# A change to a kernel

A Trainium2 kernel in raw Bass. Each change is traced through the code before it is run; then its result is given, and at the end why.

## The inputs

From the reference program:

~~~python
D_MODEL = 1024
BATCH = 1
SEQ = 512
DEPTH = 1
NSA_HEADS = 8
NSA_GROUPS = 2
HEADS_PER_GROUP = NSA_HEADS // NSA_GROUPS
HEAD_DIM = 64
NSA_WIDTH = NSA_HEADS * HEAD_DIM
KV_WIDTH = NSA_GROUPS * HEAD_DIM
CMP_BLOCK = 32
CMP_STRIDE = 16
CMP_HIDDEN = 256
SEL_BLOCK = 64
SEL_TOPK = 16
WINDOW = 512
Q_BLOCK = 64
ROPE_THETA = 10000.0
FORCED_SCORE = 1.0e4
NEG = -1.0e30
S5_WIDTH = D_MODEL // 2
S5_GROUP = 16
S5_GROUPS = S5_WIDTH // S5_GROUP
S5_STATE = 64
DT_MIN = 1.0e-3
DT_MAX = 1.0e-1
N_BRANCHES = 2
RMS_EPS = 1.0e-6
D_IN = NSA_WIDTH + 6 * KV_WIDTH + 3 * NSA_HEADS + NSA_WIDTH + 2 * S5_WIDTH + N_BRANCHES * D_MODEL
kernel_name = "hybrid_nsa_s5_gated_block"
~~~

The reference program's inputs, by name, type and shape:

~~~text
x: float32 [1, 512, 1024]
norm_g: float32 [1, 1024]
w_in: float32 [1, 1024, 4888]
cmp_pos_k: float32 [1, 32, 64]
cmp_pos_v: float32 [1, 32, 64]
cmp_w1_k: float32 [1, 2048, 256]
cmp_w2_k: float32 [1, 256, 64]
cmp_w1_v: float32 [1, 2048, 256]
cmp_w2_v: float32 [1, 256, 64]
s5_lam_re: float32 [1, 32, 64]
s5_lam_im: float32 [1, 32, 64]
s5_log_dt: float32 [1, 32]
s5_b_re: float32 [1, 32, 64, 16]
s5_b_im: float32 [1, 32, 64, 16]
s5_c_re: float32 [1, 32, 16, 64]
s5_c_im: float32 [1, 32, 16, 64]
s5_d: float32 [1, 512]
w_glu: float32 [1, 512, 512]
b_glu: float32 [1, 512]
w_proj_nsa: float32 [1, 512, 1024]
w_proj_s5: float32 [1, 512, 1024]
w_out: float32 [1, 1024, 1024]
final_g: float32 [1024]
~~~

## The kernel

This version passes the check below. Parts that the changes do not touch are left out, as marked.

~~~python
from contextlib import ExitStack
import concourse.bass as bass
from concourse import mybir
F32 = mybir.dt.float32
F32R = mybir.dt.float32r
ALU = mybir.AluOpType
ACT = mybir.ActivationFunctionType
AX_X = mybir.AxisListType.X
P = 128
T, D = 512, 1024
NT = T // P
KT = D // P
HEADS, GROUPS, DH = 8, 2, 64
HPG = HEADS // GROUPS
NC = 32
S5W = 512
SG, SC, SN = 32, 16, 64
# ... lines 18 to 21 left out
GP = SG // 2
# ... lines 23 to 28 left out
COL = dict(q=0, kc=512, vc=640, ksl=768, vsl=896, kwi=1024, vwi=1152, gl=1280, gn=1304, u=1816, gs=2328,
           mga=2840, mgb=3864)
VAL_N = 2 * P + 3 * HEADS
NRAW, NSPLIT = 3, 2
BLK = 1024
def weight_blocks():
    b = [(f"u{t}", 1) for t in range(4)] + [(f"q{t}", 1) for t in range(4)]
    b += [(n, 1) for n in ("ksl", "kwi", "kc", "vc", "val0", "val1", "val2", "gs0", "gs1")]
    b += [(n, 1) for n in ("gs2", "gs3", "gn0", "gn1", "gn2", "glu0", "gn3", "glu1")]
    for dp in range(4):
        parts = [(f"pb{dp}", 1), (f"mgb{2 * dp}", 1), (f"mgb{2 * dp + 1}", 1)]
        b += parts[1:] + parts[:1] if dp == 0 else parts
        b += [(f"pa{dp}", 1), (f"mga{2 * dp}", 1), (f"mga{2 * dp + 1}", 1)]
# ... lines 42 to 49 stand in the diff
TILE_SETS = ((3,), (0, 1), (2,))
def attention_steps():
    return [(r, b, tiles) for r in range(HPG) for b in range(2) for tiles in TILE_SETS]
def width(tiles):
    return sum(P * (i + 1) for i in tiles)
def tile_offsets(tiles):
    return [(i, width(tiles[:k])) for k, i in enumerate(tiles)]
VAL_KT = [(0, 3), (3, 6), (6, 8)]
FILL = dict(gn1=(1, 4), gn2=(7, 10), glu0=(12, 13), glu1=(15, 16), gn3=(18, 20), glu2=(22, 23), glu3=(24, 25),
            MB0=(26, 27))
FILL_BANK = dict(glu3=0, MB0=1)
def fill_pieces():
    at = {}
    for job, (s0, s1) in FILL.items():
        n = 4 if job[:3] == "glu" else KT
# ... lines 65 to 68 left out
D_TERM_AT, GELU_AT, Z_SPLIT_AT = (4, 5), (5, 6), (6, 7)
LAG = 3
def bank_plan():
    uses, reads, jobs = [0] * 8, [0] * 8, {}
    def use(job, bank, nreads=1, nfills=1):
        before = reads[bank]
# ... lines 75 to 78 left out
    def pj(job, nreads=1, banks=tuple(range(8))):
        use(job, banks[ring[0] % len(banks)], nreads)
        ring[0] += 1
    for kt in range(KT):
# ... lines 83 to 88 left out
    for r in range(2):
        use(f"CT{r}", 3 + r, 3)
# ... lines 91 to 100 left out
    for m, b in enumerate((4, 0, 1, 2)):
# ... lines 102 to 127 left out
    steps = attention_steps()
    NS = len(steps)
# ... lines 130 to 139 left out
        for job in FILL:
# ... lines 141 to 143 left out
    for dp in range(4):
        for kind in ("MB", "B", "A", "MA") if dp == 0 else ("B", "MB", "A", "MA"):
            for d in (2 * dp, 2 * dp + 1):
                if f"{kind}{d}" not in FILL:
# ... lines 148 to 155 left out
def build_program(nc, a, out):
    blocks = weight_blocks()
    block_at = {n: k for k, (n, _) in enumerate(blocks)}
    split_at, k_split = {}, 0
    for n, split in blocks:
        if split:
            split_at[n] = k_split
            k_split += 1
    split_names = [n for n, s in blocks if s]
    steps = attention_steps()
    NS = len(steps)
    pieces = fill_pieces()
    rows_before = [2 * sum(len(t) for _, _, t in steps[:s]) for s in range(NS + 1)]
    J = bank_plan()
    ctx = ExitStack()
    with ctx:
        def sb(name, shape, dt=F32):
            return ctx.enter_context(nc.sbuf_tensor(name, shape, dt))
        def shared(name, size, *sets):
            made = {}
            for tensors in sets:
                with ExitStack() as once:
                    for n, shape, dt in tensors:
                        made[n] = once.enter_context(nc.sbuf_tensor(n, shape, dt))
            sb(name, [P, size])
            return made
        hT_hi = sb("hT_hi", [P, KT, T], F32R)
        hT_lo = sb("hT_lo", [P, KT, T], F32R)
        raw = sb("raw", [P, NRAW, BLK])
        w_hi = sb("w_hi", [P, NSPLIT, BLK], F32R)
        w_lo = sb("w_lo", [P, NSPLIT, BLK], F32R)
        m = shared("room_x", 4096,
                   [("x_sb", [P, NT, D], F32)],
                   [("u_perm", [P, 4, CH, NCH], F32), ("probT", [P, 4, T], F32)],
                   [("below_w1", [P, 4, T], F32), ("w1_even", [P, 2, 4, 256], F32)],
                   [("r_sb", [P, NT, D], F32)])
        x_sb, u_perm, probT, w1_even, r_sb = (m[n] for n in ("x_sb", "u_perm", "probT", "w1_even", "r_sb"))
        qr = sb("qr", [P, HPG, T])
        m = shared("room_q", 2048, [("qn", [P, HPG, T], F32)], [("tmp", [P, 4, T], F32)])
        qn, tmp = m["qn"], m["tmp"]
        sg_nsa = tmp[:, 2:4, :]
        m = shared("room_k", 1024, [("bb", [P, 2, GP, SC], F32)], [("kr", [P, 2, T], F32)], [("gfin", [P, D], F32)])
        bb, kr, gfin = m["bb"], m["kr"], m["gfin"]
        m = shared("room_v", 1024, [("c_nat", [P, 2, 4, SN], F32)],
                   [("v_tok", [P, NT, 2, P], F32)])
# ... lines 201 to 207 stand in the diff
                   [("w1_odd", [P, 2, 4, 256], F32), ("Y_sb", [P, GP, NCH], F32)],
                   [("oT_hi", [P, 4, T], F32R), ("oT_lo", [P, 4, T], F32R)])
        W, pb_sb, k_swap, w1_odd, Y_sb, oT_hi, oT_lo = (
            m[n] for n in ("W", "pb_sb", "k_swap", "w1_odd", "Y_sb", "oT_hi", "oT_lo"))
        m = shared("room_2", 4096,
                   [("b_rows", [P, 2, P, SC], F32)],
                   [("E_re", [P, GP, CH, SC], F32), ("E_nim", [P, GP, CH, SC], F32), ("WT", [P, GP, P], F32)],
                   [("prob", [P, 4, GROUPS, T], F32)],
                   [("m_hi", [P, KT, T], F32R)])
        b_rows, E, WT, prob, m_hi = m["b_rows"], (m["E_re"], m["E_nim"]), m["WT"], m["prob"], m["m_hi"]
        m = shared("room_3", 2 * GP * (RUN + 1) * NRUN,
                   [("X", [P, 2, GP, RUN + 1, NRUN], F32)],
                   [("z_hi", [P, 4, T], F32R), ("z_lo", [P, 4, T], F32R)],
                   [("m_lo", [P, KT, T], F32R)])
        X, z_hi, z_lo, m_lo = m["X"], m["z_hi"], m["z_lo"], m["m_lo"]
        m = shared("room_4", 4096,
                   [("rows", [P, 7, P], F32), ("dt_in", [P, 2], F32)],
                   [("TT", [P, GP, CH, SC], F32), ("below_u", [P, 1024], F32), ("U_sh", [P, GP, NCH], F32)],
                   [("yT", [P, 4, T], F32)],
                   [("f_hi", [P, 4, T], F32R), ("f_lo", [P, 4, T], F32R)])
        par_rows, dt_in = m["rows"], m["dt_in"]
        TT, U_sh, yT, f_hi, f_lo = (m[n] for n in ("TT", "U_sh", "yT", "f_hi", "f_lo"))
        m = shared("room_t", 2048, [("rope", [P, 3, T], F32)], [("z", [P, 4, T], F32)])
        rope, z = m["rope"], m["z"]
        m = shared("room_m", 2048, [("q_swap", [P, HPG, T], F32)], [("sg_s5", [P, 4, T], F32)])
        q_swap, sg_s5 = m["q_swap"], m["sg_s5"]
        m = shared("room_5", 640, [("KR", [P, GP, SC], F32), ("shift", [P, CH - 1, P], F32)],
                   [("hidn", [GROUPS * NC, 2, 256], F32)])
        KR, shift, hidn = m["KR"], m["shift"], m["hidn"]
        m = shared("room_6", 512, [("CS", [P, SG, SC], F32)], [("v_blk", [P, GROUPS, HPG * DH], F32)])
# ... lines 238 to 244 stand in the diff
        d_col, bias_glu = pcol[:, 80:84], pcol[:, 84:88]
        powers_sb = sb("powers", [P, 2 * (CH + RUN + RUN2) * GP])
        pwt = sb("pwt", [P, 2, 2, CH, GP])
        hid = sb("hid", [P, 2, 2, GROUPS * NC])
        w2 = sb("w2", [P, 2, 2, DH])
        kcT = sb("kcT", [P, GROUPS, NC])
        cmask = sb("cmask", [P, 2, NT, NC])
        gate = sb("gate", [P, NT, HEADS, 3])
        nmax_c = sb("nmax_c", [P, NT, HEADS])
        den_c = sb("den_c", [P, NT, HEADS])
        coef_c = sb("coef_c", [P, NT, HEADS])
        nmax = sb("nmax", [P, 4, GROUPS, 2])
        den = sb("den", [P, 4, GROUPS, 2])
        coef = sb("coef", [P, 4, GROUPS, 2])
        g_in = sb("g_in", [P, KT])
        half_bias = sb("half_bias", [P, 4])
        rms = sb("rms", [P, 6, NT])
        ssq4 = sb("ssq4", [P, NT, 4])
# ... lines 263 to 265 left out
        for n, count in (("pw", CH), ("pq", RUN), ("ps", RUN2)):
            first = sum(2 * c * GP for _, c in table_at.values())
# ... lines 268 to 274 left out
        def sem(name):
            return ctx.enter_context(nc.semaphore(name))
        filled = [sem(f"bank{i}_filled") for i in range(8)]
        drained = [sem(f"bank{i}_drained") for i in range(8)]
        x_in = [sem(f"x{i}_in") for i in range(NT)]
        ident_in, consts_in, rows_in, dt_row_in, dt_spread, b_in, c_in, cmp_in, x_again, gfin_in, g_in_loaded = (sem(n) for n in (
            "ident_in", "consts_in", "rows_in", "dt_row_in", "dt_spread", "b_in", "c_in", "cmp_in", "x_again", "gfin_in", "g_in_loaded"))
        raw_full = [sem(f"raw{i}_full") for i in range(NRAW)]
        hi_done, lo_done, part_used = (sem(n) for n in ("w_hi_done", "w_lo_done", "w_part_used"))
        xs3_done = sem("x3_scaled")
        ssq_done, var_done, sqrt_done, xs_done, hhi_done = (sem(n) for n in (
            "ssq_done", "variance_done", "sqrt_done", "x_scaled", "hT_hi_done"))
        dve, act = sem("dve_chain"), sem("act_chain")
        s5_dt, s5_arg, s5_act, bb_built, w_first, w_built, e_built = (sem(n) for n in (
            "s5_dt", "s5_arguments", "s5_functions", "bb_built", "W_first_lag", "W_built", "E_built"))
        u_out, u_in, scan_done, y_out, y_in, yd_done, z_done, z_split = (sem(n) for n in (
            "u_scratch_out", "U_in", "scan_done", "y_scratch_out", "y_in", "y_with_D", "z_done",
            "z_split"))
# ... lines 293 to 300 stand in the diff
        y_ready = [sem(f"out{i}_low_ready") for i in range(NT)]
        y_high_ready = [sem(f"out{i}_high_ready") for i in range(NT)]
        zhi_done, fhi_done = sem("z_hi_done"), sem("f_hi_done")
        kc_zero = sem("kcT_zeroed")
        w1_in, compressed = [sem("w1_even_in"), sem("w1_odd_in")], sem("compressed")
        ohi_done = sem("oT_hi_done")
        inv_done = sem("inverse_root_done")
        u_scr = nc.dram_tensor("u_scratch", (S5W, CH, NCH), F32, kind="Internal").ap()
        y_scr = nc.dram_tensor("y_scratch", (S5W, CH, NCH), F32, kind="Internal").ap()
        w4 = W[:, :, :, :].rearrange("p (q r) e c -> p r q e c", r=2)
        def bk(job):
            return bank[J[job][0]]
        def open_bank(eng, job):
            b, before, _, _ = J[job]
# ... lines 315 to 318 left out
        def wait_fill(eng, job):
            b, _, fills, _ = J[job]
            eng.wait_ge(filled[b], fills)
        def drain(ins, job):
            ins.then_inc(drained[J[job][0]], 1)
        def wait_copied(eng, job):
            b, before, _, _ = J[job]
            eng.wait_ge(drained[b], before + 1)
        def wait_drained(eng, job):
            b, _, _, reads = J[job]
            eng.wait_ge(drained[b], reads)
        def last_job(name):
            base = name.rstrip("0123456789")
            n = name[len(base):]
            if base == "glu":
                return f"glu{2 * int(n) + 1}"
# ... lines 335 to 347 left out
        part_at = {n: k + 1 for k, n in enumerate(n for n, _ in blocks if last_job(n) is None)}
# ... lines 349 to 354 left out
        for k, (n, _) in enumerate(blocks):
# ... lines 356 to 381 left out
        def view(buf, s, dims):
            return buf[:, s, 0:dims[0] * dims[1]].rearrange("p (k n) -> p k n", n=dims[1])
        def wdims(name):
            return block_source(name)[1]
        def split_views(name):
            dims = wdims(name)
            if name == "wo3_1":
                return [f[:, 0:2, :].rearrange("p a t -> p (a t)").rearrange("p (k n) -> p k n", n=dims[1]) for f in (f_hi, f_lo)]
            return [view(w, slot(name), dims) for w in (w_hi, w_lo)]
# ... lines 391 to 393 left out
        def _(sp):
# ... lines 395 to 400 left out
            def u_from_scratch():
                sp.wait_ge(u_out, 64)
                by_pos = u_scr.rearrange("(q r c) s k -> r s c q k", r=2, c=SC)
                for par in range(2):
                    for e in range(CH):
                        row = SN * par + SC * e
                        sp.dma_start(U_sh[row:row + SC], by_pos[par, CH - 1 - e]).then_inc(u_in, 16)
            def y_through_scratch():
# ... lines 409 to 411 left out
                for par in range(2):
                    for j in range(CH):
                        for h in range(2):
                            row = SN * (par if h == 0 else 1 - par) + SC * j
                            gps = slice(GP // 2 * h, GP // 2 * h + GP // 2)
                            sp.dma_start(by_pos[par, j][:, gps], Y_sb[row:row + SC, gps]).then_inc(y_out, 16)
# ... lines 418 to 450 left out
            for k, (name, split) in enumerate(blocks):
# ... lines 452 to 455 left out
                if k >= NRAW:
                    before, was_split = blocks[k - NRAW]
                    if was_split:
                        sp.wait_ge(lo_done, split_at[before] + 1)
                    else:
                        wait_used(sp, before)
                src, dims = block_source(name)
                dst, full = view(raw, k % NRAW, dims), raw_full[k % NRAW]
# ... lines 464 to 466 left out
                elif name[:2] == "gn" or name[0] == "q":
                    c = COL[name[:-1]] + DH * int(name[-1])
                    w = a["w_in"][0].rearrange("(kt p) n -> p kt n", p=P)
                    for g in range(GROUPS):
                        sp.dma_start(dst[:, :, DH * g:DH * g + DH],
                                     w[:, :, c + HPG * DH * g:c + HPG * DH * g + DH]).then_inc(full, 16)
                elif name[:2] == "pa":
                    c = 256 * int(name[2])
                    for g in range(GROUPS):
                        w = a["w_proj_nsa"][0, HPG * DH * g:HPG * DH * g + HPG * DH, c:c + 256]
# ... lines 477 to 481 left out
                if name in ("ksl", "vc", "gs3", "gn0"):
                    compression_weights(("ksl", "vc", "gs3", "gn0").index(name))
                if name == "q3":
                    u_from_scratch()
                if name == "gn3":
                    y_through_scratch()
                if name == "pb1":
                    sp.wait_ge(oT_split, 4)
# ... lines 490 to 496 left out
            sp.wait_ge(stored, 2 * 16 * NT)
        @block.gpsimd
        def _(pl):
            pl.wait_ge(dt_row_in, 16)
            nc.gpsimd.tensor_copy(par_rows[0:GP, 2, :].rearrange("p (r n) -> p r n", r=2),
                                  dt_in[0:GP, :].unsqueeze(2).broadcast_to((GP, 2, SN))).then_inc(dt_spread, 1)
            nc.gpsimd.memset(flat_k[:, :, :, NC - 1:NC], 0.0).then_inc(flat_zero, 1)
            nc.gpsimd.memset(kcT[:, :, :], 0.0).then_inc(kc_zero, 1)
            nc.gpsimd.memset(flat_v[:, :, :, NC - 1:NC], 0.0).then_inc(flat_zero, 1)
            def low_part(lo, whole, hi, tiles, ready, signal):
                for t in tiles:
# ... lines 508 to 532 stand in the diff
            ac.dma_start(g_in[:, :], a["norm_g"][0].rearrange("(k p) -> p k", p=P)).then_inc(g_in_loaded, 16)
            def split_hi(j):
                name = split_names[j]
                dims, k = wdims(name), block_at[name]
                ac.wait_ge(raw_full[k % NRAW], raw_count[name])
                if name == "wo3_1":
                    wait_fill(ac, "B7")
                elif j >= NSPLIT:
                    wait_used(ac, split_names[j - NSPLIT])
                nc.scalar.activation(split_views(name)[0], view(raw, k % NRAW, dims), ACT.Copy)\
                    .then_inc(hi_done, 1)
            def after(name):
                if split_at[name] + NSPLIT < len(split_names):
                    split_hi(split_at[name] + NSPLIT)
            def evacuate(job, dst, src, func=ACT.Copy, **kw):
                wait_fill(ac, job)
                drain(nc.scalar.activation(dst, src, func, **kw), job)
            ac.wait_ge(ident_in, 16)
            nc.scalar.activation(rms[:, 5, 0:2], ident[:, 0:2], ACT.Sqrt)
            def square(i):
                ac.wait_ge(x_in[i], 16)
                junk = (qr, qn)[i // 2][:, 2 * (i % 2):2 * (i % 2) + 2, :].rearrange("p a b -> p (a b)")
                nc.scalar.activation(junk, x_sb[:, i, :], ACT.Square, accum_out=rms[:, 0, i:i + 1]).then_inc(ssq_done, 1)
            def root(m):
                two = slice(2 * m, 2 * m + 2)
                ac.wait_ge(var_done, m + 1)
# ... lines 559 to 565 left out
            ac.wait_ge(inv_done, 2)
            nc.scalar.activation(x_sb[:, 3, :], x_sb[:, 3, :], ACT.Copy, scale=rms[:, 3, 3:4]).then_inc(xs3_done, 1)
            ac.wait_ge(g_in_loaded, 16)
            for kt in range(KT):
                wait_fill(ac, f"xT{kt}")
# ... lines 571 to 573 left out
            wait_drained(ac, "PAR")
            nc.scalar.activation(s5p[:, 0, :], pcol[:, 2 * GP:3 * GP], ACT.Exp).then_inc(s5_dt, 1)
            ac.wait_ge(s5_arg, 1)
# ... lines 577 to 579 left out
            for t in range(4):
                evacuate(f"u{t}", u_perm[:, t].rearrange("p s (j m) -> p s j m", m=NRUN),
                         bk(f"u{t}")[:, :].rearrange("p (m j s) -> p s j m", s=CH, j=RUN))
                after(f"u{t}")
            ac.wait_ge(bb_built, 2)
# ... lines 585 to 592 left out
            def copy_out(job, swap, scale):
                wait_fill(ac, job)
# ... lines 595 to 614 left out
            ac.wait_ge(consts_in, 16 * 4)
            ac.wait_ge(w_built, 8)
# ... lines 617 to 632 left out
            for k in range(2):
                evacuate(f"TT{k}", TT[:, :, 2 * k:2 * k + 2, :].rearrange("p g j c -> p j g c"),
                         bk(f"TT{k}")[:, :].rearrange("p (j g c) -> p j g c", j=2, c=SC))
# ... lines 636 to 638 left out
            for i in range(NT):
                if i == NT - 1:
                    after("val2")
                evacuate(f"V{i}", v_tok[:, i].rearrange("p b c -> p (b c)"), bk(f"V{i}")[:, 0:2 * P])
                evacuate(f"V{i}", gate[:, i].rearrange("p h b -> p (h b)"), bk(f"V{i}")[:, 2 * P:VAL_N], ACT.Tanh, scale=0.5)
            ac.wait_ge(kr_done, 2)
            def gate_s5(t):
                evacuate(f"gs{t}", sg_s5[:, t, :], bk(f"gs{t}")[:, :], ACT.Silu)
# ... lines 647 to 649 left out
            for r, n in enumerate(("HK", "HV")):
                evacuate("H", hidn[:, r, :], bk("H")[SN * r:SN * r + SN, 0:256], ACT.Gelu_apprx_tanh)
            evacuate("HT", hid[:, :, :, :].rearrange("p r h n -> p (r h n)"), bk("HT")[:, 0:256])
            ac.wait_ge(kc_zero, 1)
            for g in range(GROUPS):
                rows = slice(DH * g, DH * g + DH)
                evacuate("KCMP", kcT[rows, g, :], bk("KCMP")[rows, 0:NC])
            for t in (2, 3):
                gate_s5(t)
            def cmp_exp(m):
                ac.wait_ge(cs_done, m + 1)
                e = e_cmp[:, 2 * m:2 * m + 2]
                nc.scalar.activation(e, e, ACT.Exp, scale=-1.0).then_inc(ce_done, 1)
            def copy_y(m):
                gp = GP // 2 * (m % 2) + m // 2 * 2
                evacuate(f"Y{m}", Y_sb[:, gp:gp + 2, :].rearrange("p a b -> p (a b)"), bk(f"Y{m}")[:, 0:2 * NCH])
            for m in range(4):
                copy_y(m)
            cmp_exp(0)
            for m in range(4, 8):
                copy_y(m)
            cmp_exp(1)
            for g in range(GROUPS):
                evacuate(f"PET{g}", peT[:, g].rearrange("p i q -> p (i q)"), bk(f"PET{g}")[:, :])
            tanh_user = [None]
            def tanh_free(user):
                if tanh_user[0]:
                    wait_drained(ac, tanh_user[0])
                tanh_user[0] = user
            def fill_part(job):
                kind, t = job[:-1], int(job[-1])
                wait_fill(ac, job)
                tanh_free(job)
                bias = half_bias[:, t:t + 1] if kind == "glu" else 0.0
                nc.scalar.activation(tmp[:, 0, :], bk(job)[:, :], ACT.Tanh, scale=0.5, bias=bias).then_inc(th_done, 1)
                if kind != "glu":
# ... lines 686 to 702 stand in the diff
                        for k, (i, c) in enumerate(tile_offsets(steps[s][2])):
                            pi = prob[:, s % 4, g, c:c + P * (i + 1)]
                            nc.scalar.activation(pi, pi, ACT.Exp, scale=-1.0, bias=nmax[:, s % 4, g, k:k + 1],
                                                 accum_out=den[:, s % 4, g, k:k + 1]).then_inc(e_done, 1)
                if s in GELU_AT:
                    for t in two_tiles(s, GELU_AT):
                        ac.wait_ge(yd_done, t + 1)
                        nc.scalar.activation(z[:, t, :].rearrange("p (m j s) -> p s j m", s=CH, j=RUN),
                                             yT[:, t, :].rearrange("p (s j m) -> p s j m", j=RUN, m=NRUN),
                                             ACT.Gelu_apprx_tanh).then_inc(z_done, 1)
                if s in pieces and s == FILL[pieces[s][0]][1] and pieces[s][0] != "MB0":
                    fill_part(pieces[s][0])
            for dp in range(4):
                for kind, user in (("MB", "B"), ("MA", "A")):
                    for d in (2 * dp, 2 * dp + 1):
# ... lines 718 to 720 left out
                        wait_fill(ac, f"{kind}{d}")
# ... lines 722 to 724 left out
                        drain(nc.scalar.activation(tmp[:, 0, :], bk(f"{kind}{d}")[:, :], ACT.Tanh, scale=0.5), f"{kind}{d}")
                        if not gate_first:
                            after(f"mg{user.lower()}{d}")
                        elif d % 2:
                            after("pb0")
            nc.scalar.activation(rms[:, 5, 2:4], ident[:, 0:2], ACT.Sqrt)
# ... lines 731 to 735 left out
            for i in range(NT):
                ac.wait_ge(r_done, i + 1)
# ... lines 738 to 740 left out
            for i in range(NT):
                ac.wait_ge(r_done, NT + 1 + i // 2)
                square(1, i, slice(512, 768))
            for i in range(NT):
                ac.wait_ge(r_done, NT + 3 + i)
                square(2, i, slice(768, 1024))
                ac.wait_ge(fin_var, i + 1)
                nc.scalar.activation(rms[:, 2, i:i + 1], rms[:, 1, i:i + 1], ACT.Sqrt).then_inc(fin_sqrt, 1)
                ac.wait_ge(root_done, i + 1)
# ... lines 750 to 752 left out
        def _(pe):
            def mm3(dst, w, x, first, last):
                nc.tensor.matmul(dst, w[0], x[1], start=first, stop=False, skip_group_check=True)
                nc.tensor.matmul(dst, w[1], x[0], start=False, stop=False, skip_group_check=True)
                return nc.tensor.matmul(dst, w[0], x[0], start=False, stop=last, skip_group_check=True)
            def weights(name):
                pe.wait_ge(lo_done, split_at[name] + 1)
# ... lines 760 to 786 left out
            for i in range(NT):
                if i < 3:
                    pe.wait_ge(xs_done, i + 1)
# ... lines 790 to 834 left out
            for g in range(SG):
                gp, par = g // 2, g % 2
                ins = nc.tensor.matmul(bk("KR")[SN * par:SN * par + SN, SC * gp:SC * gp + SC],
                                       W[:, g].rearrange("p e c -> p (e c)"), CS[:, g, :], start=True, stop=True,
                                       skip_group_check=True)
# ... lines 840 to 867 left out
            for k in range(2):
                open_bank(pe, f"TT{k}")
                for jj in range(2):
                    j = 2 * k + jj
                    down = shift[:, j, :] if j < CH - 1 else ident[:, :]
                    ins = nc.tensor.matmul(bk(f"TT{k}")[:, 256 * jj:256 * jj + 256], down,
                                           KR[:, :, :].rearrange("p g c -> p (g c)"), start=True, stop=True,
                                           skip_group_check=True)
# ... lines 876 to 928 left out
            for half in range(2):
                for g in range(GROUPS):
                    ins = nc.tensor.matmul(bk("KCMP")[DH * g:DH * g + DH, 0:NC], w2[:, 0, half, :],
                                           hid[:, 0, half, NC * g:NC * g + NC], start=(half == 0), stop=(half == 1),
                                           skip_group_check=True)
# ... lines 934 to 946 left out
            for m in range(2):
                open_bank(pe, f"SCC{m}")
                for ii in range(2):
                    i = 2 * m + ii
                    for r in range(HPG):
                        c = (ii * HPG + r) * GROUPS * NC
                        ins = nc.tensor.matmul(bk(f"SCC{m}")[:, c:c + GROUPS * NC], qn[:, r, P * i:P * i + P],
                                               kcT[:, :, :].rearrange("p g c -> p (g c)"), start=True, stop=True,
                                               skip_group_check=True)
# ... lines 956 to 960 left out
            pe.wait_ge(e_built, 4)
            for n in range(4):
                for h in range(2):
                    open_bank(pe, f"Y{2 * n + h}")
                for k in range(2):
                    quads = []
                    for h in range(2):
                        for par in range(2):
                            to = SN * (par if h == 0 else 1 - par)
                            quads.append((h, par, GP // 2 * h + 2 * n + k, slice(SN * par, SN * par + SN),
                                          bk(f"Y{2 * n + h}")[to:to + SN, NCH * k:NCH * k + NCH]))
                    for h, par, gp, rows, dst in quads:
                        nc.tensor.matmul(dst, TT[rows, gp].rearrange("p j c -> p (j c)"), U_sh[rows, gp, :],
                                         start=True, stop=False, skip_group_check=True)
                    for ri in range(2):
                        for h, par, gp, rows, dst in quads:
                            ins = nc.tensor.matmul(dst, E[ri][rows, gp].rearrange("p j c -> p (j c)"),
                                                   X[rows, ri, gp, 0:RUN, :].rearrange("p j m -> p (j m)"), start=False, stop=(ri == 1),
                                                   skip_group_check=True)
# ... lines 980 to 982 left out
            pe.wait_ge(cm_done, 1)
            for g in range(GROUPS):
                four_transposes(f"PET{g}", [e_cmp[:, i, HPG * g:HPG * g + HPG, :].rearrange("p h c -> p (h c)")
                                            for i in range(NT)])
            wait_drained(pe, "VCMP")
            def scores(s):
                r, b, tiles = steps[s]
                for g in range(GROUPS):
                    open_bank(pe, f"S{g}_{s}")
                for i, c in tile_offsets(tiles):
                    n = P * (i + 1)
                    for g in range(GROUPS):
                        rows = slice(DH * g, DH * g + DH)
                        ins = nc.tensor.matmul(bk(f"S{g}_{s}")[:, c:c + n], qr[rows, r, P * i:P * i + P],
                                               kr[rows, b, 0:n], start=True, stop=True, skip_group_check=True)
                        if i == tiles[-1]:
                            fill(ins, f"S{g}_{s}")
            def blocks_of(tiles):
                return [(kt, [(i, c) for i, c in tile_offsets(tiles) if i >= kt]) for kt in range(tiles[-1] + 1)]
            def transposes(w):
# ... lines 1003 to 1015 stand in the diff
                r, b, tiles = steps[w]
                o = bk(f"O{r}")
                if w % 6 == 0:
                    open_bank(pe, f"O{r}")
                    for g in range(GROUPS):
                        wait_drained(pe, f"PET{g}")
                        nc.tensor.matmul(o[DH * g:DH * g + DH, :], v_blk[:, g, DH * r:DH * r + DH],
                                         peT[:, g].rearrange("p i q -> p (i q)"), start=True, stop=False, skip_group_check=True)
                for g in range(GROUPS):
                    wait_drained(pe, f"PT{g}_{w}")
                col = 0
                for kt, at in blocks_of(tiles):
                    n = P * len(at)
                    for g in range(GROUPS):
                        ins = nc.tensor.matmul(o[DH * g:DH * g + DH, P * at[0][0]:P * at[0][0] + n],
                                               v_tok[:, kt, b, DH * g:DH * g + DH], probT[:, 2 * (w % 2) + g, col:col + n],
                                               start=False, stop=(kt == tiles[-1]), skip_group_check=True)
                        if kt == tiles[-1]:
                            ins.then_inc(pv_done, 1)
                    col += n
            pe.wait_ge(qr_done, HPG)
# ... lines 1037 to 1039 left out
            for s in range(NS + LAG + 1):
                w = s - LAG
                if s < NS:
                    scores(s)
                if 0 <= w < NS:
                    transposes(w)
                if s in pieces:
                    job, k0, k1 = pieces[s]
# ... lines 1048 to 1050 left out
                    elif kind == "glu":
                        pe.wait_ge(z_split, 4)
                        half_block(job, f"glu{t // 2}", (z_hi, z_lo), P * (t % 2), (k0, k1))
# ... lines 1054 to 1057 left out
            for dp in range(4):
                if dp == 0:
                    channel_major("MB1", "mgb1")
                pe.wait_ge(f_split, 4)
                for d in (2 * dp, 2 * dp + 1):
                    half_block(f"B{d}", f"pb{dp}", (f_hi, f_lo), P * (d % 2))
# ... lines 1064 to 1066 left out
                pe.wait_ge(oT_split, 4)
# ... lines 1068 to 1110 left out
        def _(ve):
            V = nc.vector
            chain = [0]
            def link(ins):
                chain[0] += 1
                ins.then_inc(dve, 1)
                ve.wait_ge(dve, chain[0])
# ... lines 1118 to 1135 left out
            for m in range(2):
# ... lines 1137 to 1139 left out
                for i in (0, 1) if m == 0 else (2,):
                    V.tensor_scalar(x_sb[:, i, :], x_sb[:, i, :], rms[:, 3, i:i + 1], None, MUL).then_inc(xs_done, 1)
            ve.wait_ge(g_in_loaded, 16)
            for kt in range(KT):
                ve.wait_ge(hhi_done, kt + 1)
                drain(V.scalar_tensor_tensor(out=hT_lo[:, kt, :], in0=bk(f"xT{kt}")[:, :], scalar=g_in[:, kt:kt + 1],
                                             in1=hT_hi[:, kt, :].bitcast(F32), op0=MUL, op1=SUB), f"xT{kt}")
            wait_fill(ve, "PAR")
            drain(V.tensor_copy(pcol[:, :], bk("PAR")[:, 0:88]), "PAR")
# ... lines 1149 to 1184 left out
            for o, (z0, z1), op in ((bb[:, 0], (ZRE, ZIM), SUB), (bb[:, 1], (ZIM, ZRE), ADD)):
                drain(V.tensor_tensor(ta, b_re, per_channel(z0), MUL), "B")
                ins = V.tensor_tensor(tb, b_im, per_channel(z1), MUL)
                drain(ins, "B")
# ... lines 1189 to 1205 left out
            def products(table, n, re, im, cross, qs):
                shape = (P, GP // 2, n, SC)
                size = GP // 2 * n * SC
                pr, pi = (table[:, r, 0:n, qs].rearrange("p k q -> p q k").unsqueeze(3).broadcast_to(shape) for r in range(2))
# ... lines 1210 to 1215 left out
            for r in range(2):
                wait_fill(ve, f"CT{r}")
                sign = (1.0, -1.0)[r]
                cv = bk(f"CT{r}")[0:SN, :]
                drain(V.tensor_scalar(CS[SN * r:SN * r + SN].rearrange("p g c -> p (g c)"), cv, sign, None, MUL), f"CT{r}")
                cv = cv.rearrange("p (q r c) -> p r q c", r=2, c=SC)
                for par in range(2):
                    drain(V.tensor_scalar(CT[SN * par:SN * par + SN, r], cv[:, par], sign, None, MUL), f"CT{r}")
# ... lines 1224 to 1231 left out
            def build_e(cross, h):
                pa, pb = products(pw_sb, CH, CT[:, 0], CT[:, 1], cross, halves[h])
                V.tensor_tensor(E[int(cross)][:, halves[h]], pa, pb, SUB if cross else ADD).then_inc(e_built, 1)
                ve.wait_ge(e_built, 2 * int(cross) + h + 1)
            ve.wait_ge(consts_in, 16 * 4)
            def rotate(n, job, dst, swap, sine, cos, done, count):
# ... lines 1238 to 1242 left out
                drain(V.tensor_tensor(dst, bk(job)[:, :], cos, MUL), job)
                wait_drained(ve, job)
                V.tensor_tensor(dst, dst, sx_a[:, :], ADD).then_inc(done, 1)
                ve.wait_ge(done, count)
# ... lines 1247 to 1250 left out
            def flatten(r):
                job, flat = (("kc", flat_k), ("vc", flat_v))[r]
                wait_fill(ve, job)
                for jp in range(2):
                    to = slice(DH * jp, DH * jp + DH)
                    for g in range(GROUPS):
                        src = bk(job)[DH * g:DH * g + DH, :].rearrange("p (n k j) -> p j k n", k=8, j=2)
                        for kh in range(2):
                            ins = V.tensor_tensor(flat[to, 8 * kh:8 * kh + 8, g, 0:NC - 1], src[:, jp, :, kh:kh + NC - 1],
                                                  pos[to, r, 8 * kh:8 * kh + 8].unsqueeze(2).broadcast_to((DH, 8, NC - 1)),
                                                  ADD)
                            drain(ins, job)
# ... lines 1263 to 1288 left out
            def carry_in(dst, src, power, shape, done=None):
# ... lines 1290 to 1292 left out
                for r, (s0, s1), op in ((0, (src[0], src[1]), SUB), (1, (src[1], src[0]), ADD)):
# ... lines 1294 to 1297 left out
                    if r and done is not None:
                        last.then_inc(done, 1)
# ... lines 1300 to 1333 left out
            V.tensor_scalar(gate[:, :, :, :], gate[:, :, :, :], 1.0, None, ADD).then_inc(gate_done, 1)
            ve.wait_ge(vz_done, 1)
            wait_fill(ve, "VCMP")
            for r in range(HPG):
                rows = slice(NC * r, NC * r + NC)
                drain(V.tensor_copy(v_blk[rows, :, DH * r:DH * r + DH],
                                    bk("VCMP")[rows, 0:GROUPS * DH].rearrange("p (g d) -> p g d", g=GROUPS)), "VCMP")
            wait_fill(ve, "H")
            for m in range(2):
                job = f"SCC{m}"
                wait_fill(ve, job)
                for ii in range(2):
                    i = 2 * m + ii
                    src = bk(job)[:, 256 * ii:256 * ii + 256].rearrange("p (r g c) -> p g r c", g=GROUPS, c=NC)
                    drain(V.tensor_tensor(e_cmp[:, i].rearrange("p (g r) c -> p g r c", g=GROUPS), src,
                                          cmask[:, 1, i].unsqueeze(1).unsqueeze(1).broadcast_to((P, GROUPS, HPG, NC)), ADD), job)
                wait_drained(ve, job)
                tiles = slice(2 * m, 2 * m + 2)
                e, low = e_cmp[:, tiles], nmax_c[:, tiles]
                link(V.tensor_reduce(low, e, AX_X, ALU.min))
                V.tensor_tensor(e, e, low.unsqueeze(3).broadcast_to((P, 2, HEADS, NC)), SUB).then_inc(cs_done, 1)
            for m in range(2):
                tiles = slice(2 * m, 2 * m + 2)
                e = e_cmp[:, tiles]
                ve.wait_ge(ce_done, m + 1)
                tt(e, e, cmask[:, 0, tiles].unsqueeze(2).broadcast_to((P, 2, HEADS, NC)), MUL)
                link(V.tensor_reduce(den_c[:, tiles], e, AX_X, ALU.add))
            ve.wait_ge(gate_done, 1)
            ts(den_c[:, :, :], den_c[:, :, :], 1.0e-30, None, ALU.max)
            link(V.reciprocal(coef_c[:, :, :], den_c[:, :, :]))
            tt(coef_c[:, :, :], coef_c[:, :, :], gate[:, :, :, 0], MUL)
            V.tensor_tensor(e_cmp[:, :, :, :], e_cmp[:, :, :, :],
                            coef_c[:, :, :].unsqueeze(3).broadcast_to((P, NT, HEADS, NC)), MUL).then_inc(cm_done, 1)
            def fill_part(n, job):
                kind, t = job[:-1], int(job[-1])
                ve.wait_ge(th_done, n + 1)
                if job == "glu0":
                    ve.wait_ge(z_split, 4)
                if kind == "glu":
                    drain(V.scalar_tensor_tensor(out=z[:, t, :], in0=tmp[:, 0, :], scalar=1.0, in1=z[:, t, :],
# ... lines 1374 to 1377 left out
                    V.tensor_copy(f_hi[:, t, :], z[:, t, :]).then_inc(fhi_done, 1)
                else:
                    drain(V.scalar_tensor_tensor(out=sg_nsa[:, t % 2, :], in0=tmp[:, 0, :], scalar=1.0, in1=bk(job)[:, :],
                                                 op0=ADD, op1=MUL), job)
            def gate_pair(c):
                job = f"O{c}"
                ve.wait_ge(pv_done, 12 * (c + 1))
                wait_drained(ve, f"gn{c}")
                if c > 0:
                    ve.wait_ge(oT_split, c)
                drain(V.tensor_tensor(tmp[:, 1, :], bk(job)[:, :], sg_nsa[:, c % 2, :], MUL), job)
                wait_drained(ve, job)
                V.tensor_copy(oT_hi[:, c, :], tmp[:, 1, :]).then_inc(ohi_done, 1)
            for m in range(8):
                wait_fill(ve, f"Y{m}")
            ve.wait_ge(kr_done, 2)
            fill_part(0, "gn0")
            fills = 1
            def masked(s, g):
                job = f"S{g}_{s}"
                wait_fill(ve, job)
                for k, (i, c) in enumerate(tile_offsets(steps[s][2])):
# ... lines 1400 to 1425 stand in the diff
                    fill_part(fills, pieces[s - 1][0])
                    fills += 1
# ... lines 1428 to 1437 stand in the diff
                        V.scalar_tensor_tensor(out=yT[:, t, :], in0=u_perm[:, t].rearrange("p s k -> p (s k)"),
                                               scalar=d_col[:, t:t + 1], in1=yT[:, t, :], op0=MUL, op1=ADD)\
                         .then_inc(yd_done, 1)
                if s in Z_SPLIT_AT:
                    for t in two_tiles(s, Z_SPLIT_AT):
                        ve.wait_ge(z_done, t + 1)
                        V.tensor_copy(z_hi[:, t, :], z[:, t, :]).then_inc(zhi_done, 1)
            gate_pair(HEADS // 2 - 1)
            ve.wait_ge(oT_split, HEADS // 2)
            for dp in range(4):
                for d in (2 * dp, 2 * dp + 1):
                    wait_drained(ve, f"MB{d}")
                    wait_fill(ve, f"B{d}")
                    drain(V.scalar_tensor_tensor(out=tmp[:, 1 + d % 2, :], in0=tmp[:, 0, :], scalar=1.0,
                                                 in1=bk(f"B{d}")[:, :], op0=ADD, op1=MUL), f"B{d}")
                for d in (2 * dp, 2 * dp + 1):
                    wait_drained(ve, f"MA{d}")
                    wait_fill(ve, f"A{d}")
                    drain(V.scalar_tensor_tensor(out=tmp[:, 3, :], in0=tmp[:, 0, :], scalar=1.0,
# ... lines 1457 to 1459 left out
                    tt(tmp[:, 3, :], tmp[:, 3, :], tmp[:, 1 + d % 2, :], ADD)
                    link(V.tensor_copy(m_hi[:, d, :], tmp[:, 3, :]))
                    V.tensor_tensor(m_lo[:, d, :], tmp[:, 3, :], m_hi[:, d, :].bitcast(F32), SUB).then_inc(m_split, 1)
# ... lines 1463 to 1465 left out
            def residual(job, tiles, cols):
                wait_fill(ve, job)
                n, width = tiles.stop - tiles.start, cols.stop - cols.start
                r2 = r_sb[:, tiles, cols]
                V.scalar_tensor_tensor(out=r2, in0=bk(job)[:, 0:n * width].rearrange("p (i c) -> p i c", i=n), scalar=0.125,
                                       in1=r2, op0=MUL, op1=ADD).then_inc(r_done, 1)
            def times_gain(tiles, cols):
                r = r_sb[:, tiles, cols]
                n, width = tiles.stop - tiles.start, cols.stop - cols.start
                V.tensor_tensor(r, r, gfin[:, cols].unsqueeze(1).broadcast_to((P, n, width)), MUL).then_inc(rg_done, 1)
# ... lines 1476 to 1484 left out
            for i in range(NT):
                residual(f"W3_{i}", slice(i, i + 1), slice(768, 1024))
                ve.wait_ge(fin_sq, 2 * NT + i + 1)
                link(V.tensor_reduce(rms[:, 0, i:i + 1], ssq4[:, i:i + 1, 0:3], AX_X, ALU.add))
# ... lines 1489 to 1531 left out
~~~

## The check

Each version is built for the chip and then run in the instruction-level simulator with its race detector on. The run must end, and the outputs must be finite and agree with the reference within bounds. A version can fail by a data race, a semaphore race, a deadlock, NaN or inf, wrong values, a read of memory that it has not written, or a refusal by the build. The simulator fills memory that was never written with NaN and refuses most reads of bytes that still belong to an earlier tile.

## Change 1, to the kernel above

~~~diff
--- before.py
+++ after.py
@@ -42,8 +42,6 @@
     b += [(f"wa{n}", 1) for n in range(4)]
     b += [(f"wo{q}_{h}", 1) for q in (2, 3) for h in range(2)]
     return b
-F_LOW_AFTER = ["gn3", "glu1", "mgb0", "mgb1"]
-O_LOW_AFTER = ["gn3", "glu1", "mgb0", "pb0"]
 def two_tiles(step, steps):
     k = steps.index(step)
     return 2 * k, 2 * k + 1
@@ -201,7 +199,9 @@
         c_nat, v_tok = m["c_nat"], m["v_tok"]
         m = shared("room_flat", 2048,
                    [("flat_k", [P, 16, GROUPS, NC], F32), ("flat_v", [P, 16, GROUPS, NC], F32)],
-                   [("peT", [P, GROUPS, NT, P], F32), ("e_cmp", [P, NT, HEADS, NC], F32)])
+                   [("peT", [P, GROUPS, NT, P], F32), ("e_cmp", [P, NT, HEADS, NC], F32)],
+                   [("below_diag", [P, GROUPS, NT, P], F32), ("diag_a", [P, GROUPS, 2, P], F32), ("diag_b", [P, GROUPS, 2, P], F32)])
+        diag = [m["diag_a"], m["diag_b"]]
         flat_k, flat_v, peT, e_cmp = (m[n] for n in ("flat_k", "flat_v", "peT", "e_cmp"))
         m = shared("room_1", 4096,
                    [("W", [P, SG, CH, SC], F32), ("pb_sb", [P, 512], F32), ("k_swap", [P, 2, T], F32)],
@@ -238,7 +238,9 @@
         CS, v_blk = m["CS"], m["v_blk"]
         causal = sb("causal", [P, T])
         ident = sb("ident", [P, P])
-        CT = sb("CT", [P, 2, GP, SC])
+        m = shared("room_c", 512, [("CT", [P, 2, GP, SC], F32)], [("diag_c", [P, GROUPS, 2, P], F32)])
+        CT = m["CT"]
+        diag.append(m["diag_c"])
         s5p = sb("s5p", [P, 15, GP])
         pcol = sb("pcol", [P, 88])
         pos = pcol[:, 48:80].rearrange("p (r k) -> p r k", r=2)
@@ -293,8 +295,8 @@
         halves_swapped, sin_set = sem("halves_swapped"), sem("sine_in_psum")
         qr_done, kr_done, gate_done, flat_zero, vz_done = (sem(n) for n in (
             "q_roped", "k_roped", "gates_done", "flat_zeroed", "v_blk_zeroed"))
-        cs_done, ce_done, cm_done, e_done, p_done, pv_done = (sem(n) for n in (
-            "cmp_shifted", "cmp_exp", "cmp_masked", "exp_done", "prob_done", "pv_done"))
+        cs_done, ce_done, cm_done, e_done, coef_done, diag_done, pv_done = (sem(n) for n in (
+            "cmp_shifted", "cmp_exp", "cmp_masked", "exp_done", "coef_done", "diagonals_done", "pv_done"))
         bias_done, th_done, f_split, oT_split, m_split, r_done, fin_sq, fin_var, fin_sqrt, rg_done, root_done, stored = (sem(n) for n in (
             "half_bias_done", "tanh_done", "f_split", "oT_split", "merged_split", "residual_done", "final_squares", "final_variance",
             "final_sqrt", "times_gain", "final_root", "stored"))
@@ -508,25 +510,57 @@
                     pl.wait_ge(ready, t + 1)
                     nc.gpsimd.tensor_tensor(lo[:, t, :], whole[:, t, :], hi[:, t, :].bitcast(F32),
                                             ALU.subtract).then_inc(signal, 1)
-            for j, name in enumerate(split_names):
-                if j == 0:
-                    pl.wait_ge(xs_done, NT - 1)
+            def weights_low(name):
+                j = split_at[name]
                 pl.wait_ge(hi_done, j + 1)
                 hi, lo = split_views(name)
                 nc.gpsimd.tensor_tensor(lo, view(raw, block_at[name] % NRAW, wdims(name)), hi.bitcast(F32),
                                         ALU.subtract).then_inc(lo_done, 1)
-                if name == "glu0":
-                    low_part(z_lo, z, z_hi, range(4), zhi_done, z_split)
-                if name in O_LOW_AFTER:
-                    c = O_LOW_AFTER.index(name)
-                    pl.wait_ge(ohi_done, c + 1)
-                    nc.gpsimd.tensor_tensor(oT_lo[:, c, :], tmp[:, 1, :], oT_hi[:, c, :].bitcast(F32),
-                                            ALU.subtract).then_inc(oT_split, 1)
-                if name in F_LOW_AFTER:
-                    low_part(f_lo, z, f_hi, [F_LOW_AFTER.index(name)], fhi_done, f_split)
+            def heads_low(c):
+                pl.wait_ge(ohi_done, c + 1)
+                nc.gpsimd.tensor_tensor(oT_lo[:, c, :], tmp[:, 1, :], oT_hi[:, c, :].bitcast(F32),
+                                        ALU.subtract).then_inc(oT_split, 1)
+            def diagonals(w):
+                r, b, tiles = steps[w]
+                if w >= 3:
+                    wait_fill(pl, f"PT1_{w - 3}")
+                pl.wait_ge(coef_done, w + 1)
+                for g in range(GROUPS):
+                    for k, i in enumerate(tiles):
+                        nc.gpsimd.tensor_scalar(diag[w % 3][:, g, k, :], ident[:, :], coef[:, w % 4, g, k:k + 1],
+                                                gate[:, i, HPG * g + r, 1 + b:2 + b], ALU.mult, ALU.mult).then_inc(diag_done, 1)
+            pl.wait_ge(xs_done, NT - 1)
+            first_in_attention = split_at["gn2"]
+            for name in split_names[:first_in_attention]:
+                weights_low(name)
                 if name == "val0":
                     wait_fill(pl, "KR")
                     nc.gpsimd.memset(v_blk[:, :, :], 0.0).then_inc(vz_done, 1)
+            done = first_in_attention
+            wait_fill(pl, "PET1")
+            pl.wait_ge(e_built, 4)
+            pl.wait_ge(gate_done, 1)
+            for s in range(NS + LAG + 1):
+                if 1 <= s <= NS:
+                    diagonals(s - 1)
+                if s == 0:
+                    weights_low("gn2")
+                    done += 1
+                if s - 1 in pieces and s - 1 == FILL[pieces[s - 1][0]][1]:
+                    job = pieces[s - 1][0]
+                    if job[:2] == "gn" or job in ("glu1", "glu3"):
+                        weights_low(split_names[done])
+                        done += 1
+                if s - 1 in Z_SPLIT_AT:
+                    low_part(z_lo, z, z_hi, two_tiles(s - 1, Z_SPLIT_AT), zhi_done, z_split)
+                for t in range(4):
+                    if s - 2 == FILL[f"glu{t}"][1]:
+                        low_part(f_lo, z, f_hi, [t], fhi_done, f_split)
+                if s >= 11 and s % 6 == 5:
+                    heads_low((s - 11) // 6)
+            heads_low(HEADS // 2 - 1)
+            for name in split_names[done:]:
+                weights_low(name)
         @block.scalar
         def _(ac):
             ac.dma_start(ident[:, :], a["ident"]).then_inc(ident_in, 16)
@@ -686,17 +720,9 @@
                     after(job)
                 elif t % 2:
                     after(f"glu{t // 2}")
-            def copy_probs(w):
-                n = width(steps[w][2])
-                if w >= 2:
-                    ac.wait_ge(pv_done, 2 * (w - 1))
-                evacuate(f"PT1_{w}", probT[:, 2 * (w % 2) + 1, 0:n], bk(f"PT1_{w}")[:, 0:n])
             ac.wait_ge(bias_done, 1)
             fill_part("gn0")
             for s in range(NS + LAG + 1):
-                w = s - LAG
-                if 0 <= w < NS:
-                    copy_probs(w)
                 if s < NS:
                     for g in range(GROUPS):
                         wait_drained(ac, f"S{g}_{s}")
@@ -1003,13 +1029,13 @@
                 tiles = steps[w][2]
                 for g in range(GROUPS):
                     job = f"PT{g}_{w}"
-                    pe.wait_ge(p_done, rows_before[w] + len(tiles) * (g + 1))
+                    pe.wait_ge(diag_done, rows_before[w] + len(tiles) * (g + 1))
                     open_bank(pe, job)
                     col = 0
                     for kt, at in blocks_of(tiles):
                         for i, c in at:
-                            ins = nc.tensor.transpose(bk(job)[:, col:col + P], prob[:, w % 4, g, c + P * kt:c + P * kt + P],
-                                                      ident[:, :])
+                            ins = nc.tensor.matmul(bk(job)[:, col:col + P], prob[:, w % 4, g, c + P * kt:c + P * kt + P],
+                                                   diag[w % 3][:, g, tiles.index(i), :], start=True, stop=True, skip_group_check=True)
                             col += P
                     fill(ins, job)
             def weighted_values(w):
@@ -1400,26 +1426,20 @@
                     n = P * (i + 1)
                     drain(V.tensor_tensor_reduce(prob[:, s % 4, g, c:c + n], bk(job)[:, c:c + n], causal[:, T - n:T], 1.0,
                                                  3.0e38, ADD, ALU.min, nmax[:, s % 4, g, k:k + 1]), job)
-            def copy_probs(w):
+            def copy_probs(w, g):
                 n = width(steps[w][2])
-                wait_fill(ve, f"PT0_{w}")
+                wait_fill(ve, f"PT{g}_{w}")
                 if w >= 2:
                     ve.wait_ge(pv_done, 2 * (w - 1))
-                drain(V.tensor_copy(probT[:, 2 * (w % 2), 0:n], bk(f"PT0_{w}")[:, 0:n]), f"PT0_{w}")
-            def normalise(s):
-                r, b, tiles = steps[s]
+                drain(V.tensor_copy(probT[:, 2 * (w % 2) + g, 0:n], bk(f"PT{g}_{w}")[:, 0:n]), f"PT{g}_{w}")
+            def coefficients(s):
                 ve.wait_ge(e_done, rows_before[s + 1])
-                n = len(tiles)
-                link(V.reciprocal(coef[:, s % 4, :, 0:n], den[:, s % 4, :, 0:n]))
-                for g in range(GROUPS):
-                    for k, (i, c) in enumerate(tile_offsets(tiles)):
-                        pi = prob[:, s % 4, g, c:c + P * (i + 1)]
-                        V.tensor_scalar(pi, pi, coef[:, s % 4, g, k:k + 1], gate[:, i, HPG * g + r, 1 + b:2 + b], MUL, MUL)\
-                         .then_inc(p_done, 1)
+                n = len(steps[s][2])
+                V.reciprocal(coef[:, s % 4, :, 0:n], den[:, s % 4, :, 0:n]).then_inc(coef_done, 1)
             for s in range(NS + LAG + 1):
                 w = s - LAG
                 if 0 <= w < NS:
-                    copy_probs(w)
+                    copy_probs(w, 0)
                 if s >= 10 and s % 6 == 4:
                     gate_pair((s - 10) // 6)
                 if s - 1 in pieces and s - 1 == FILL[pieces[s - 1][0]][1] and pieces[s - 1][0] != "MB0":
@@ -1428,10 +1448,13 @@
                 if s < NS:
                     if s >= 4:
                         wait_fill(ve, f"PT1_{s - 4}")
-                    for g in range(GROUPS):
-                        masked(s, g)
+                    masked(s, 0)
                 if 1 <= s <= NS:
-                    normalise(s - 1)
+                    coefficients(s - 1)
+                if 0 <= w < NS:
+                    copy_probs(w, 1)
+                if s < NS:
+                    masked(s, 1)
                 if s in D_TERM_AT:
                     ve.wait_ge(y_in, 16)
                     for t in two_tiles(s, D_TERM_AT):
~~~

### Trace

1. Hunks in order.
 - `F_LOW_AFTER` and `O_LOW_AFTER` are removed.
 - `room_flat` gains a third set: `below_diag` (1024 floats), `diag_a` and `diag_b` (512 each).
 - `CT` moves into `room_c` (512 floats) beside `diag_c`.
 - Semaphore `p_done` is replaced by `coef_done` and `diag_done`.
 - The Pool stream is rewritten: `weights_low`, `heads_low`, `diagonals`, and a loop over s = 0..27.
 - ACT loses its `copy_probs` of PT1.
 - PE replaces each transpose of `prob` by a matmul against `diag[w % 3]`.
 - DVE copies both PT0 and PT1, loses `normalise`, gains `coefficients`, and splits `masked` into g=0 and g=1.

2. Room sizes. `flat_k` and `flat_v` are 16*2*32 = 1024 floats each. `peT` is 2*4*128 = 1024 and `e_cmp` is 4*8*32 = 1024. `below_diag` covers exactly `peT`, so `diag_a` and `diag_b` lie at 1024..2047, over `e_cmp` and not over `peT`. `CT` is 2*16*16 = 512 and `diag_c` is 2*2*128 = 512. There is no growth, and `peT`, still read by `weighted_values` at w%6==0, is untouched.

3. Can Pool overwrite `e_cmp` or `CT` while they are live? The final write of `e_cmp` increments `cm_done`; PE waits for that and reads all of `e_cmp` in PET0 and PET1. Pool has `wait_fill(pl, "PET1")`. The Trainium skill's TensorE page says matmuls start and complete in program order, so PET0 is covered. The printed `CT` readers are the `build_e` products. They precede the `tensor_tensor` that increments `e_built`, and Pool waits for 4, the last of `2*cross + h + 1`. Other `CT` readers, if any, are in left-out lines.

4. Meaning of the matmul. Output = lhsT.T @ rhs, with lhsT = prob[q, k block] and rhs = diag[q, q]. That gives out[k, q] = prob[q, k] * coef[q] * gate[q], the old normalised transpose. Off-diagonal entries are `ident` zeros times finite numbers, and every prob block read has kt <= i, inside the width written by `masked`. The exponential is at most 1, so no inf meets a zero. Operands are F32 in SBUF, output is 128 fp32 columns, and each block is its own start/stop matmul in disjoint columns. Nothing accumulates, so cleared bits in the bank do no harm. `tiles.index(i)` is 0 or 1, within the diag dimension 2.

5. Pool `tensor_scalar`. Input is `ident` in SBUF, both scalars are [P,1] fp32 in SBUF, and output is SBUF; no PSUM operand. Who orders the load of `ident`? ACT has `ac.wait_ge(ident_in, 16)` ahead of its splits, and Pool waits on `hi_done`. `gate` is closed by `gate_done`, `coef` by `coef_done`.

6. Counts. Steps cycle through tile sets of sizes 1, 2, 1. `rows_before` is 0, 2, 6, 8. For w=1 Pool adds 4 increments to the 2 present, g=0 first. PE waits for 2+2=4, then 2+4=6. For w=23: rows_before[23]=62, and the waits are 63 and 64. They match. `coef_done` gets one increment per step, reaching 24 at DVE s=24, which satisfies `diagonals(23)`.

7. PE now reads `prob` as ACT left it. The chain is `e_done` rows_before[s+1] at DVE, then `coef_done`, Pool, `diag_done`, PE. It closes transitively.

8. Reuse of slots.
 - `diag[w%3]` is rewritten after PT1_{w-3} fills, PE's last reader.
 - `prob[s%4]` is rewritten after `wait_fill(ve, PT1_{s-4})`; `masked(s, 1)` comes after the same wait.
 - `coef[s%4]` is rewritten at DVE s+1, after that wait at s, and PT1_{s-4} required `diag_done` of s-4, so Pool has finished reading.
 - `den[s%4]`: the reciprocal no longer uses `link`. ACT's rewrite follows the drained S banks of s. DVE reached those through PT1_{s-4}, which depended on `coef_done` of s-4. The missing self-wait leaves no hazard: no DVE instruction reads `coef` afterwards, and the DVE's own rewrite of `coef` four steps later follows that wait on PT1_{s-4}, which depended on `coef_done` of s-4.
 - `probT` rows for g=1 use the same `pv_done` 2*(w-1) as before.

9. Weights order on Pool. `gn2` is handled at s=0. At s=5 (gn1 ended at 4) comes glu0; s=11, gn3; s=17, block glu1; s=21, mgb0; s=26, mgb1. ACT issues the high halves before its loop (gn2) and at s=4, 10, 16, 20, 25: the same order, one step earlier. PE needs gn2 at 7, glu0 at 12, gn3 at 18, glu1 at 22, mgb0 at 26, and mgb1 after the loop. Each is ready. SP's raw slots: glu1 waits for gn2 low, mgb0 for glu0 low, mgb1 for gn3 low, pb0 for glu1 low; none is late.
 Could moving gn2 behind PET1 stall the prologue? Its high half follows `fill_part("gn0")`, already behind ACT's PET copies, so no.

10. Other low parts. z: DVE writes high tiles at s=6 and 7, Pool consumes pairs at s=7 and 8, and PE waits for 4 at s=12. f: DVE steps 14, 17, 24, 26; Pool steps 15, 18, 25, 27, in order t=0..3. Heads: DVE `gate_pair` at 10, 16, 22 and after the loop; Pool at 11, 17, 23 and after. `gate_pair(c)` waits `oT_split` c, hence tmp[:,1] is safe. SP's wait at pb1 for 4 precedes nothing that the last head needs.

11. Does `oT_lo[0]` overwrite `Y_sb` under a DMA? The DVE waits `y_in` at s=4 before `gate_pair(0)`, and `ohi_done` carries that order to Pool. The wait joining `y_out` to `y_in` is in left-out lines, and Pool still follows `ohi_done`.

12. Cycles in the attention loop, middle trip s=10. PE: scores(10), transposes(7). The latter needs diag(7), made at Pool s=8 from DVE s=8. DVE s=10: PT0_7, gate, PT1_6, S0_10, e_done of 9, PT1_7, S1_10. PT1_7 is filled by PE after scores(10). Could its bank be that of S1_10? Then PE would wait for a drain that DVE places after PT1_7, a deadlock which the old ACT copy could avoid. The bank numbers stand in left-out lines of `bank_plan`; nothing printed shows such sharing. If the previous tenant comes from an earlier step, its drain lies in an earlier DVE trip. At s=0..2 no PT exists; at 24..27 no S exists, and `coefficients(23)` runs at s=24.

13. Drains: PT jobs still get one drain each, now by DVE alone, so the plan's counts hold. ACT's removed wait on `pv_done` guarded only its own `probT` write. Remaining printed uses of `p_done` and the removed lists: none.

14. Weighing. Counts, slots and overlays close. The riskiest new access is Pool's write of `diag_a` and `diag_b` over `e_cmp`, closed by `wait_fill(pl, "PET1")`. The remaining doubt is the unseen bank assignment for PT1 against S1. The forecast is that the version passes.

Verdict before the run: it passes the check (chance of passing: 84 in 100).

### Result

The version passed the check. It also gave the right result on a Trainium2 chip.

## Why change 1 passed

A near version failed with a data race:

~~~text
RaceCondition: Single-core race (core 0)
WRITE(w_lo) without proper synchronization with prior op READ(w_lo) which is PE instruction #2128, but this WRITE is only synchronized with PE instructions through #2091.
Prior Instruction I-3724 :  PE Matmult out=[dt.float32@bank6_set+256:[[512, 128], [1, 256]]] in=[dt.float32r@w_lo_set:[[2048, 128], [1, 256]], dt.float32r@m_hi_set+2432:[[4096, 128], [1, 128]]] start_tensor_calc=False stop_tensor_calc=False tile_size=(128, 128) tile_position=(0, 0) 
[cut]
~~~

From that version to this one:

~~~diff
--- before.py
+++ after.py
@@ -514,7 +514,6 @@
                 j = split_at[name]
                 pl.wait_ge(hi_done, j + 1)
-                dims, k = wdims(name), block_at[name]
-                w = view(raw, k % NRAW, dims)
-                nc.gpsimd.tensor_tensor(view(w_lo, j % NSPLIT, dims), w, view(w_hi, j % NSPLIT, dims).bitcast(F32),
+                hi, lo = split_views(name)
+                nc.gpsimd.tensor_tensor(lo, view(raw, block_at[name] % NRAW, wdims(name)), hi.bitcast(F32),
                                         ALU.subtract).then_inc(lo_done, 1)
             def heads_low(c):
~~~

The place that could break is the last weight block. For `wo3_1` ACT does not call `wait_used`; it only does `wait_fill(ac, "B7")`. That wait says PE has finished with `f_hi` and `f_lo`, not with a slot of `w_hi` or `w_lo`. It is sound only because `split_views` sends `wo3_1` to `f_hi, f_lo`. Pool follows through `hi_done`, and this version writes `lo` from the same `split_views(name)`.

The near version wrote `view(w_lo, j % NSPLIT, dims)` for every block. The printed list has 57 blocks, all split, so `wo3_1` has j = 56 and slot 0, shared with j = 54, `wo2_1`. Pool's write then had behind it only the `B7` wait and ACT's earlier waits, of which the latest slot wait is that of `wo3_0` for j = 53, `wo2_0`; none of these covers `wo2_1`. The message fits: PE #2128 reads `w_lo_set` at offset 0 together with `m_hi`, while the write is ordered only through #2091. It does not name the block; `wo2_1` is the likely one. PE's operands come from `f_lo` if it uses `split_views`, so wrong values would be likely as well (not run).

The rule comes from the code and the message: a wait protects only the buffers whose last reader comes no later than the instruction it names. The new overlays hold separately, through `wait_fill(pl, "PET1")` and `pl.wait_ge(e_built, 4)`.

The trace in hindsight. The forecast was right. Steps 3, 6, 8 and 12 carry it: overlays, `diag_done` counts, slot reuse and the order within a trip. Recounted, the `diag_done` waits for w = 23 are 63 and 64, and the Pool trips 5, 11, 17, 21 and 26 are right.

Step 9 stopped at mgb1 and never followed `for name in split_names[done:]` to `wo3_1`, whose destination differs; that is the block the near version broke, so this risk was left unclosed.

Steps 3 and 11 leaned on left-out lines for other `CT` readers and for `y_out`, and step 12 left the banks of `PT1` against `S1` open. The pass shows no deadlock or race from them in the simulator.

To carry over. When a loop over weight blocks is rewritten as a helper, check the block whose destination and wait are special: each engine's write must go to the buffer that this block's wait protects, down to the last block.
